# A change to a kernel

A Trainium2 kernel in raw Bass. Each change is traced through the code before it is run; then its result is given, and at the end why.

## The inputs

From the reference program:

~~~python
D_MODEL = 1024
BATCH = 1
SEQ = 512
DEPTH = 1
DEC_BATCH = 8
DEC_SEQ = 4
PAST_LEN = 2048
PAGE_SIZE = 128
MLA_HEADS = 8
Q_LORA = 384
KV_LORA = 256
NOPE_DIM = 128
ROPE_DIM = 64
V_DIM = 128
ROPE_THETA = 10000.0
Q_BLOCK = 128
SSM_HEADS = 32
SSM_HEAD_DIM = 64
D_INNER = SSM_HEADS * SSM_HEAD_DIM
SSM_GROUPS = 4
HEADS_PER_GROUP = SSM_HEADS // SSM_GROUPS
D_STATE = 128
CONV_W = 4
CONV_DIM = D_INNER + 2 * SSM_GROUPS * D_STATE
SSD_BLOCK = 128
N_MEM = 256
MEM_HEADS = 4
MEM_HEAD_DIM = 256
MEM_WIDTH = MEM_HEADS * MEM_HEAD_DIM
D_FF = 4 * D_MODEL
N_BRANCH = 3
ALPHA = (2 * DEPTH) ** 0.25
BETA = (8 * DEPTH) ** -0.25
LN_EPS = 1e-5
RMS_EPS = 1e-6
IN_SIZES = (Q_LORA, KV_LORA, ROPE_DIM, D_INNER, CONV_DIM, SSM_HEADS, MEM_WIDTH, N_BRANCH * D_MODEL)
D_IN = Q_LORA + KV_LORA + ROPE_DIM + D_INNER + CONV_DIM + SSM_HEADS + MEM_WIDTH + N_BRANCH * D_MODEL
kernel_name = "hybrid_mla_ssd_mem_decoder_step"
F32 = jnp.float32
~~~

The reference program's inputs, by name, type and shape:

~~~text
x_prompt: float32 [1, 512, 1024]
x_sample: float32 [8, 4, 1024]
mem_prompt: float32 [1, 256, 1024]
cache_ckv: float32 [160, 128, 256]
cache_krope: float32 [160, 128, 64]
page_table: int32 [8, 16]
cache_mem_k: float32 [8, 256, 4, 256]
cache_mem_v: float32 [8, 256, 4, 256]
state_ssm: float32 [8, 32, 64, 128]
state_conv: float32 [8, 3, 3072]
w_in: float32 [1024, 9952]
q_norm_g: float32 [384]
w_uq: float32 [384, 8, 192]
kv_norm_g: float32 [256]
w_uk: float32 [256, 8, 128]
w_uv: float32 [256, 8, 128]
conv_w: float32 [4, 3072]
conv_b: float32 [3072]
dt_bias: float32 [32]
a_log: float32 [32]
d_skip: float32 [32]
ssm_norm_g: float32 [2048]
w_mem_k: float32 [1024, 4, 256]
w_mem_v: float32 [1024, 4, 256]
b_gate: float32 [3072]
w_o_mla: float32 [1024, 1024]
w_o_ssm: float32 [2048, 1024]
w_o_mem: float32 [1024, 1024]
w_out: float32 [1024, 1024]
ln1_g: float32 [1024]
ln1_b: float32 [1024]
w_up: float32 [1024, 4096]
b_up: float32 [4096]
w_down: float32 [4096, 1024]
b_down: float32 [1024]
ln2_g: float32 [1024]
ln2_b: float32 [1024]
~~~

## The kernel

This version passes the check below. Parts that the changes do not touch are left out, as marked.

~~~python
import numpy as np
from contextlib import ExitStack
P = 128
D_MODEL, SEQ, DEC_BATCH, DEC_SEQ = 1024, 512, 8, 4
PAGE, N_PAGES, N_POOL = 128, 16, 160
MLA_HEADS, Q_LORA, KV_LORA, NOPE, ROPE, V_DIM = 8, 384, 256, 128, 64, 128
SSM_HEADS, HEAD_DIM, GROUPS, D_STATE, CONV_W = 32, 64, 4, 128, 4
D_INNER = SSM_HEADS * HEAD_DIM
CONV_DIM = D_INNER + 2 * GROUPS * D_STATE
N_MEM, MEM_HEADS, MEM_DIM = 256, 4, 256
D_FF = 4 * D_MODEL
ALPHA = 2 ** 0.25
LN_EPS, RMS_EPS = 1e-5, 1e-6
THETA = 10000.0
NS = DEC_BATCH * DEC_SEQ
NS3 = 3 * NS
T = SEQ + NS
HT = T // 2
KC = D_MODEL // P
NB = SEQ // P
HG = SSM_HEADS // GROUPS
# ... lines 22 to 24 left out
NC = CONV_DIM // P
# ... lines 26 to 30 left out
FC = D_FF // P
RING = 4
BLOCK = 1024
# ... lines 34 to 55 left out
def constants():
# ... lines 57 to 80 left out
    half = ROPE // 2
    pos = np.concatenate([np.arange(SEQ), np.tile(N_PAGES * PAGE + np.arange(DEC_SEQ), DEC_BATCH)])
    inv = (np.float32(THETA) ** (-np.arange(half, dtype=np.float32) / half)).astype(np.float32)
# ... lines 84 to 93 left out
class Count:
    def __init__(self, sem, start=0):
        self.sem, self.k = sem, start
    def next(self, n=1):
        self.k += n
        return self.k
    def value(self):
        return self.k
# ... lines 102 to 115 left out
MERGE_SPLIT = 2 * (KC - 1)
# ... lines 117 to 147 left out
              "mg_ready", "x_read"]
SEMAPHORES += [f"{n}_in_slot{i}" for n in ("keys", "rows") for i in range(4)]
SEMAPHORES += [f"x{c}_loaded" for c in range(KC // 2)]
SEMAPHORES += [f"cum{i}_loaded" for i in range(2)]
# ... lines 152 to 158 stand in the diff
    import concourse.bass as bass
    F, R, I32 = mybir.dt.float32, mybir.dt.float32r, mybir.dt.int32
    ACT, ALU, AX = mybir.ActivationFunctionType, mybir.AluOpType, mybir.AxisListType
    MUL, ADD, SUB, MAX, MIN = ALU.mult, ALU.add, ALU.subtract, ALU.max, ALU.min
    with ExitStack() as ctx:
        def sb(name, cols, dt=F, rows=P):
            return ctx.enter_context(nc.sbuf_tensor(name, [rows, cols], dt))
        with ExitStack() as whole_weights:
            ring = whole_weights.enter_context(nc.sbuf_tensor("ring", [P, RING * BLOCK], F))
# ... lines 168 to 172 left out
        with ExitStack() as whole_x:
            xt = whole_x.enter_context(nc.sbuf_tensor("xt", [P, KC * T], F))
# ... lines 175 to 178 left out
        mark = sb("mark", 2, F, 1)
# ... lines 180 to 182 left out
        with ExitStack() as until_merged:
            def early(name, cols):
                return until_merged.enter_context(nc.sbuf_tensor(name, [P, cols], F))
# ... lines 186 to 189 left out
        with ExitStack() as for_merge:
            for_merge.enter_context(nc.sbuf_tensor("under_low", [P, (D_INNER // P + KC) * T + M_LOW_AT], F))
            m_low = for_merge.enter_context(nc.sbuf_tensor("m_low", [P, KC * T], R))
        ROUNDED_AT, ROUNDED = 18016, 6320
        with ExitStack() as rounded_work:
            rounded_work.enter_context(nc.sbuf_tensor("under_rounded", [P, (D_INNER // P + KC) * T + ROUNDED_AT], F))
            rounded = rounded_work.enter_context(nc.sbuf_tensor("rounded", [P, ROUNDED], R))
        with ExitStack() as high_parts:
            high_parts.enter_context(nc.sbuf_tensor("under_work", [P, (D_INNER // P + KC) * T], F))
# ... lines 199 to 201 left out
        f_parts = sb("f_parts", 2 * FC // 2 * T + 4 * BLOCK, R)
        acc = [ctx.enter_context(nc.psum_tensor(f"acc{a}", [P, 2, 512], F)) for a in range(2)]
        bank = [ctx.enter_context(nc.psum_tensor(f"bank{a}", [P, 512], F)) for a in range(4)]
        def C(name):
            at, n = _C[name]
            return cst[:, at:at + n]
        def V(name, j=0):
            at, n = _V[name]
            return vecs[:, at + j:at + j + 1]
        def chunks(tensor, n):
            return tensor[:, 0:n * T].rearrange("p (c t) -> p c t", t=T)
        X, BR, AT = chunks(xt, KC), chunks(branch, D_INNER // P), chunks(attended, KC)
# ... lines 214 to 221 left out
        sem = {name: ctx.enter_context(nc.semaphore(name)) for name in SEMAPHORES}
        class Counts:
# ... lines 224 to 226 left out
            def next(self, name, n=1):
                return self.of[name].next(n)
            def value(self, name):
                return self.of[name].value()
            def skip(self, name, n=1):
                self.of[name].next(n)
# ... lines 233 to 321 left out
        stats = [k(4) for _ in range(NB)]
# ... lines 323 to 385 left out
        M_SCALE = MEM_DIM ** -0.5
# ... lines 387 to 389 left out
        X0_H, X0_L = (f_parts[:, X0_AT + i * KC * T:X0_AT + (i + 1) * KC * T].rearrange("p (c t) -> p c t", t=T)
# ... lines 391 to 393 left out
        MG_H, MG_L = chunks(mg_parts, KC), chunks(x_parts, 2 * KC)[:, KC:2 * KC, :]
        k = Carver(f_parts, 2 * FC // 2 * T + 4 * BLOCK)
        HALF_F = FC // 2
        hid_h, hid_l = (k(HALF_F * T).rearrange("p (c t) -> p c t", t=T) for _ in range(2))
# ... lines 398 to 408 stand in the diff
        k = Carver(attended, KC * T)
        relu, square = [k(T) for _ in range(2)], [k(T) for _ in range(2)]
        k = Carver()
# ... lines 412 to 417 stand in the diff
        block = ctx.enter_context(nc.Block())
        @block.gpsimd
        def _(pool):
            pool.memset(mark[0:1, 0:1], 0.0).then_inc(sem["acc0_free"], CREDIT["acc0_free"])
            pool.memset(act_mark[0:1, 0:1], 0.0).then_inc(sem["acc1_free"], CREDIT["acc1_free"])
            for i, name in enumerate(("blocks_begun", "keys_used", "rows_used", "split_begun")):
                pool.memset(grant[0:1, i:i + 1], 0.0).then_inc(sem[name], CREDIT[name])
            t = Counts(pool, {})
            for g in range(GROUPS):
# ... lines 427 to 429 left out
                pool.tensor_tensor(c_mask, C_[:, SEQ:T].rearrange("p (o t) -> p o t", o=1).broadcast_to([P, DEC_BATCH,
                        NS]), C("bmask").rearrange("p (b t) -> p b t", t=NS), MUL).then_inc(sem["c_masked"], 1)
# ... lines 432 to 457 left out
                pool.tensor_tensor(sq_sum, zc[0], zc[2], ADD).then_inc(sem["sq_added"], 1)
# ... lines 459 to 475 left out
            for b in range(DEC_BATCH):
                pool.wait_ge(sem["mem_used"], DEC_BATCH + b - 3)
                pool.tensor_tensor(q_b[b % 4], ms_prob_t.rearrange("p b (h n) -> p (b h) n", n=NS), C("bmask")[:,
                        b * NS:(b + 1) * NS].rearrange("p (o t) -> p o t", o=1).broadcast_to([P, 8, NS]),
                        MUL).then_inc(sem["q_b_ready"], 1)
            def split_block(i):
                s, (hi, lo) = (SPLIT_FROM + i) % RING, split_of(i)
                pool.wait_ge(sem["hi_ready"], t.next("hi_ready"))
                pool.tensor_tensor(lo, ring[:, s * BLOCK:(s + 1) * BLOCK], hi.bitcast(F),
                        SUB).then_inc(sem["split_ready"], 1)
# ... lines 486 to 507 stand in the diff
        @block.sync
        def _(sp):
            block_at = Count(None)
            def load(n=1):
                for _ in range(n):
                    at = block_at.value()
                    s = at % RING
                    if at >= SPLIT_FROM + RING:
                        sp.wait_ge(sem["split_ready"], HEAD_SPLIT + at - RING - SPLIT_FROM + 1)
                    elif at == SPLIT_FROM + RING - 1:
                        sp.wait_ge(sem["split_begun"], CREDIT["split_begun"] + 1)
                    elif at >= RING:
                        sp.wait_ge(sem["blocks_begun"], CREDIT["blocks_begun"] + at - RING + 2)
# ... lines 521 to 523 left out
            def load_cum(pair):
                g, hp = pair // GC, pair % GC
                if pair >= 2:
                    sp.wait_ge(sem["y_ready"], pair - 1)
# ... lines 528 to 531 left out
            def load_cum_s(g):
                if g:
                    sp.wait_ge(sem["y_s_ready"], g)
# ... lines 535 to 583 left out
            def cached_mem(n):
# ... lines 585 to 594 left out
                sp.dma_start(dst, src).then_inc(sem[f"mem_in_slot{i}"], 16)
            load(2)
            sp.wait_ge(sem["keys_used"], CREDIT["keys_used"] + 4 * DEC_BATCH)
            sp.wait_ge(sem["stored"], 4 * 16)
            sp.dma_start(mk, o["mem_k"]).then_inc(sem["mem_loaded"], 16)
            def load_x(*cs):
                for c in cs:
                    sp.dma_start(X[:, c, :], x_t[:, c, :]).then_inc(sem["x0_loaded"], 16)
# ... lines 603 to 620 left out
            load_x(5)
            cached_mem(12), cached_mem(13)
            load()
            load_x(6, 7)
# ... lines 625 to 631 stand in the diff
            t = Counts(act, {"acc0_free": 1, "acc1_free": 1})
            for c in range(1, KC, 2):
                act.dma_start(X[:, c, :], x_t[:, c, :]).then_inc(sem[f"x{c // 2}_loaded"], 16)
            act.dma_start(vecs[:, :], vec).then_inc(sem["const_loaded"], 16)
            act.dma_start(st_conv, conv_state).then_inc(sem["state_and_ids_loaded"], 16)
            act.dma_start(page_ids[:, :], pages).then_inc(sem["state_and_ids_loaded"], 16)
            act.wait_ge(sem["acc1_free"], 1)
            act.wait_ge(sem["const_loaded"], 2 * 16)
            def root(a):
                act.wait_ge(sem["var_ready"], t.next("var_ready"))
                act.activation(a, a, ACT.Ln).then_inc(sem["act_step"], 1)
                act.wait_ge(sem["act_step"], t.next("act_step"))
                act.activation(a, a, ACT.Exp, scale=-0.5).then_inc(sem["rstd_ready"], 1)
                t.skip("rstd_ready")
            def squares(n_sq, *parts):
                for c, of in parts:
                    act.wait_ge(sem["centred"], t.next("centred"))
                    act.activation(n_sq[:, c, of], X[:, c, of], ACT.Square).then_inc(sem["squared"], 1)
            def inverse_std():
                for of in halves:
                    act.wait_ge(sem["var_ready"], t.next("var_ready"))
                    act.activation(inv[:, of], inv[:, of], ACT.Ln, bias=C("eps")).then_inc(sem["act_step"], 1)
# ... lines 654 to 668 stand in the diff
                last = i - (3 if i < GROUP_SPLIT else 2)
                if last >= 0:
                    act.wait_ge(sem["blocks_begun"], CREDIT["blocks_begun"] + SPLIT_AT[last] + 2)
                act.wait_ge(sem[f"weights_in_slot{s}"], 16 * loaded_before(at + 1, s))
                act.activation(w_high_of(i), ring[:, s * BLOCK:(s + 1) * BLOCK], ACT.Copy).then_inc(sem["hi_ready"], 1)
                t.skip("hi_ready")
            def round_chunks(high_parts, whole, cs):
                for c in cs:
                    act.activation(high_parts[c], whole[:, c, :], ACT.Copy).then_inc(sem["rounded"], 1)
            def split_block(i):
                s, (hi, _) = (SPLIT_FROM + i) % RING, split_of(i)
                if i < MERGE_SPLIT + 2:
                    act.wait_ge(sem["split_begun"], CREDIT["split_begun"] + i)
                elif i != MERGE_SPLIT + N_SPLIT[0] + 2:
                    act.wait_ge(sem["split_begun"], CREDIT["split_begun"] + i - 1)
                act.wait_ge(sem[f"weights_in_slot{s}"], t.next(f"weights_in_slot{s}", 16))
                act.activation(hi, ring[:, s * BLOCK:(s + 1) * BLOCK], ACT.Copy).then_inc(sem["hi_ready"], 1)
                act.wait_ge(sem["hi_ready"], t.next("hi_ready"))
            t.skip("acc0_ready"), t.skip("acc0_free")
            act.wait_ge(sem["dt_v"], t.next("dt_v"))
            act.activation(dtw["u"], dtw["abs"], ACT.Exp, scale=-1.0).then_inc(sem["dt_u"], 1)
            act.wait_ge(sem["dt_u"], t.next("dt_u"))
            act.activation(na[:, 0:1], V("alog")[0:SSM_HEADS], ACT.Exp).then_inc(sem["dt_u"], 1)
            act.wait_ge(sem["dt_u"], t.next("dt_u"))
            act.wait_ge(sem["dt_v"], t.next("dt_v"))
            act.activation(dtw["ln"], dtw["w"], ACT.Ln).then_inc(sem["dt_u"], 1)
# ... lines 695 to 744 left out
            for g in range(GROUPS):
# ... lines 746 to 757 left out
                    act.activation(rstd, rstd, ACT.Ln).then_inc(sem["act_step"], 1)
                    act.wait_ge(sem["act_step"], t.next("act_step"))
                    act.activation(rstd, rstd, ACT.Exp, scale=-0.5).then_inc(sem["g_rstd_ready"], 1)
                def decays(h):
# ... lines 762 to 765 left out
                    for c in range(NB):
                        act.activation(toks(d, c), toks(r, c), ACT.Relu, scale=-1.0,
                                bias=cum_tm[:, c, g * HG + h:g * HG + h + 1]).then_inc(sem["act_step"], 1)
                    act.wait_ge(sem["act_step"], t.next("act_step", NB))
# ... lines 770 to 894 left out
                act.wait_ge(sem["acc1_free"], t.value("acc1_free"))
# ... lines 896 to 932 left out
            for b in range(DEC_BATCH):
# ... lines 934 to 948 left out
                act.wait_ge(sem["acc1_ready"], t.next("acc1_ready"))
                act.activation(v2(gates[:, b, :]), accv(1), ACT.Tanh, scale=0.5,
                        bias=bias_of(0, b)).then_inc(sem["acc1_free"], 1)
# ... lines 952 to 960 left out
            for h in range(MEM_HEADS):
                for qb in range(NB):
                    act.wait_ge(sem["max_ready"], t.next("max_ready"))
                    act.activation(m_prob[qb], bank[qb // 2][:, qb % 2 * N_MEM:(qb % 2 + 1) * N_MEM], ACT.Exp,
                            scale=M_SCALE, bias=m_stats[qb][:, 1:2],
# ... lines 966 to 987 left out
            for c in range(KC):
                act.activation(X0_H[:, c, :], X[:, c, :], ACT.Copy).then_inc(sem["rounded"], 1)
# ... lines 990 to 995 left out
            for c in range(KC):
                act.activation(M_L[:, c, :], BR[:, c, :], ACT.Copy).then_inc(sem["rounded"], 1)
            t.skip("rounded", 2 * KC)
            split_block(1)
            act.wait_ge(sem["acc1_ready"], t.value("acc1_ready"))
            for c in range(KC):
                act.wait_ge(sem["low_even"], t.next("low_even", 4 * KC + 1 if c == 0 else 1))
                act.activation(M_H[:, c, :], BR[:, c, :], ACT.Copy).then_inc(sem["high_ready"], 1)
            for j in range(1, KC):
                read_gate(2, j)
                split_block(2 * j)
                if j < KC - 1:
                    split_block(2 * j + 1)
            whole = slice(0, T)
            act.wait_ge(sem["act_over"], 2)
            act.preload_act_table_set(LN_EXP)
            for i in range(1, 6):
                split_block(MERGE_SPLIT + i)
            squares(out_sq, *((c, whole) for c in range(3)))
# ... lines 1015 to 1026 stand in the diff
            squares(down_sq, *((c, whole) for c in range(3)))
            for c in range(3, KC - 1):
                if c > 3:
                    squares(down_sq, (c - 1, whole))
                split_block(last + 2 * c + 2)
# ... lines 1032 to 1038 stand in the diff
            t = Counts(dve, {"acc0_free": 1, "acc1_free": 1})
            dve.wait_ge(sem["const_loaded"], 2 * 16)
            dve.wait_ge(sem["state_and_ids_loaded"], 2 * 16)
            dve.wait_ge(sem["acc0_free"], 1)
            def maxima(pairs, scale, signal):
                for scores, stats in pairs:
                    m = dve.reduce_max(stats[:, 0:1], scores, AX.X)
                m.then_inc(sem["dve_step"], 1)
                dve.wait_ge(sem["dve_step"], t.next("dve_step"))
                for _, stats in pairs:
                    dve.tensor_scalar(stats[:, 1:2], stats[:, 0:1], -scale, None, MUL).then_inc(sem[signal], 1)
            def weights(p, stats, exped, signal):
                dve.wait_ge(sem[exped], t.next(exped))
                dve.reciprocal(stats[:, 3:4], stats[:, 2:3]).then_inc(sem["dve_step"], 1)
                dve.wait_ge(sem["dve_step"], t.next("dve_step"))
                dve.tensor_scalar(p, p, stats[:, 3:4], None, MUL).then_inc(sem[signal], 1)
            def sums(n_sq, prepare, add):
                for c in range(3):
# ... lines 1057 to 1060 left out
                    if c == 1:
                        dve.tensor_tensor(x_sum, X[:, 0, :], X[:, 1, :], ADD).then_inc(sem["partly_summed"], 1)
                        t.skip("partly_summed")
                dve.wait_ge(sem["sums_ready"], t.next("sums_ready"))
                for half, of in enumerate(halves):
                    dve.tensor_scalar(mean[:, of], bank[half][:, 0:HT], 4.0 / D_MODEL, None,
                            MUL).then_inc(sem["shift_read"], 1)
                dve.wait_ge(sem["shift_read"], t.next("shift_read", 2))
                for c in range(3):
                    dve.tensor_tensor(X[:, c, :], X[:, c, :], mean, SUB).then_inc(sem["centred"], 1)
                t.skip("centred", 3)
                prepare(3).then_inc(sem["dve_step"], 1)
                dve.wait_ge(sem["dve_step"], t.next("dve_step"))
                for c in range(3, KC - 1):
                    p = c % 2
                    dve.wait_ge(sem[f"acc{p}_ready"], t.next(f"acc{p}_ready"))
                    dve.tensor_tensor(v2(X[:, c, :]), v2(X[:, c, :]), accv(p), ADD).then_inc(sem["centred"], 1)
                    dve.wait_ge(sem["centred"], t.next("centred"))
                    prepare(c + 1).then_inc(sem[f"acc{p}_free"], 1)
                    dve.wait_ge(sem[f"acc{p}_free"], t.next(f"acc{p}_free"))
                    dve.tensor_tensor(x_sum, X[:, 2, :] if c == 3 else x_sum, X[:, c, :],
                            ADD).then_inc(sem["dve_step"], 1)
                    dve.wait_ge(sem["dve_step"], t.next("dve_step"))
                    for j in range(1, 4) if c == 3 else (c,):
                        dve.wait_ge(sem["squared"], t.next("squared", 2 if j == 1 else 1))
                        dve.tensor_tensor(sq_part, n_sq[:, 0, :] if j == 1 else sq_part, n_sq[:, j, :],
                                ADD).then_inc(sem["partly_summed" if j == KC - 2 else "dve_step"], 1)
# ... lines 1088 to 1094 stand in the diff
                    dve.wait_ge(sem[ready], t.next(ready))
                    dve.tensor_tensor(x7[:, of], x7[:, of], acc[1][:, half, 0:HT], ADD).then_inc(sem["centred"], 1)
                t.skip("centred", 2)
                for half, of in enumerate(halves):
                    dve.wait_ge(sem["norm_summed"], t.next("norm_summed"))
                    done = "dve_step" if half else "acc1_free"
                    dve.tensor_scalar(delta[:, of], bank[half][:, 0:HT], 1.0 / D_MODEL, None,
# ... lines 1102 to 1104 left out
                            op1=MUL).then_inc(sem["dve_step"], 1)
                    dve.wait_ge(sem["dve_step"], t.next("dve_step"))
                    dve.scalar_tensor_tensor(out=inv[:, of], in0=bank[2 + half][:, 0:HT], scalar=1.0 / D_MODEL,
                            in1=neg_sq[:, of], op0=MUL, op1=ADD).then_inc(sem["var_ready"], 1)
                t.skip("var_ready", 2), t.skip("squared", 2)
                def recentre(c, of):
                    x = X[:, c, of]
                    dve.tensor_tensor(x, x, delta[:, of], SUB).then_inc(sem["dve_step"], 1)
                    dve.wait_ge(sem["dve_step"], t.next("dve_step"))
                def scale(c, of, own):
                    x = X[:, c, of]
                    if not own:
# ... lines 1117 to 1145 stand in the diff
                    ADD).then_inc(sem["acc0_free"], 1)
            dve.wait_ge(sem["acc0_free"], t.next("acc0_free"))
            dve.scalar_tensor_tensor(out=w["abs"], in0=w["v"], scalar=-1.0, in1=w["v"], op0=MUL,
                    op1=MAX).then_inc(sem["dt_v"], 1)
            dve.wait_ge(sem["dt_v"], t.next("dt_v"))
            dve.wait_ge(sem["dt_u"], t.next("dt_u", 2))
            dve.tensor_scalar(w["w"], w["u"], 1.0, None, ADD).then_inc(sem["dt_v"], 1)
            dve.wait_ge(sem["dt_v"], t.next("dt_v"))
            dve.tensor_scalar(w["d"], w["w"], -1.0, None, ADD).then_inc(sem["dve_step"], 1)
            dve.wait_ge(sem["dve_step"], t.next("dve_step"))
            dve.tensor_scalar(w["e"], w["d"], 0.0, None, ALU.is_equal).then_inc(sem["dve_step"], 1)
            dve.wait_ge(sem["dve_step"], t.next("dve_step"))
            dve.tensor_tensor(w["d"], w["d"], w["e"], ADD).then_inc(sem["dve_step"], 1)
            dve.wait_ge(sem["dve_step"], t.next("dve_step"))
            dve.reciprocal(w["r"], w["d"]).then_inc(sem["dve_step"], 1)
            dve.wait_ge(sem["dve_step"], t.next("dve_step"))
            dve.tensor_tensor(w["r"], w["r"], w["u"], MUL).then_inc(sem["dve_step"], 1)
            dve.wait_ge(sem["dve_step"], t.next("dve_step"))
            dve.wait_ge(sem["dt_u"], t.next("dt_u"))
            dve.tensor_tensor(w["ln"], w["ln"], w["e"], ADD).then_inc(sem["dve_step"], 1)
            dve.wait_ge(sem["dve_step"], t.next("dve_step"))
            dve.tensor_tensor(w["r"], w["r"], w["ln"], MUL).then_inc(sem["dve_step"], 1)
            dve.wait_ge(sem["dve_step"], t.next("dve_step"))
            dve.tensor_scalar(w["dt"], w["v"], 0.0, None, MAX).then_inc(sem["dve_step"], 1)
            dve.wait_ge(sem["dve_step"], t.next("dve_step"))
            dve.tensor_tensor(w["dt"], w["dt"], w["r"], ADD).then_inc(sem["dve_step"], 1)
            dve.wait_ge(sem["dve_step"], t.next("dve_step"))
            dve.tensor_scalar(na[:, 1:2], na[:, 0:1], -1.0, None, MUL).then_inc(sem["dve_step"], 1)
            dve.wait_ge(sem["dve_step"], t.next("dve_step"))
            dve.tensor_scalar(w["dta"], w["dt"], na[:, 1:2], None, MUL).then_inc(sem["dve_step"], 1)
            dve.wait_ge(sem["dve_step"], t.next("dve_step"))
            dve.tensor_tensor_scan(w["cum"], C("scanmask")[0:SSM_HEADS, :], w["dta"], 0.0, MUL,
                    ADD).then_inc(sem["dve_step"], 1)
            dve.wait_ge(sem["dve_step"], t.next("dve_step"))
# ... lines 1180 to 1184 left out
                dve.tensor_scalar(halved, halved, 0.5, None, MUL).then_inc(sem["dve_step"], 1)
            dve.wait_ge(sem["dve_step"], t.next("dve_step"))
            for j in range(2):
                dve.memset(ext[j][:, 0:3], 0.0)
            dve.wait_ge(sem["dve_step"], t.next("dve_step"))
# ... lines 1190 to 1196 left out
                        DEC_SEQ:EXT_S], 1.0, None, MUL).then_inc(sem["dve_step"], 1)
                dve.wait_ge(sem["dve_step"], t.next("dve_step"))
# ... lines 1199 to 1201 left out
                dve.wait_ge(sem["dve_step"], t.next("dve_step"))
# ... lines 1203 to 1226 left out
                        NB * SSM_HEADS:(NB + 1) * SSM_HEADS]).then_inc(sem["dve_step"], 1)
            dve.wait_ge(sem["dve_step"], t.next("dve_step", 2))
# ... lines 1229 to 1243 left out
                    MUL).then_inc(sem["dve_step"], 1)
            dve.wait_ge(sem["dve_step"], t.next("dve_step"))
# ... lines 1246 to 1249 left out
                    dve.wait_ge(sem["rounded"], t.next("rounded"))
                    dve.tensor_tensor(low[c], whole[:, c, :], high_parts[c].bitcast(F), SUB).then_inc(sem["low_even"], 1)
# ... lines 1252 to 1254 left out
                dve.wait_ge(sem["hi_ready"], t.next("hi_ready"))
                dve.tensor_tensor(ring_parts[:, of], ring[:, of], w_high_of(i).bitcast(F), SUB).then_inc(sem["split_ready"], 1)
# ... lines 1257 to 1324 left out
                        o=1).broadcast_to([NS, HG, NS]), SUB).then_inc(sem["dve_step"], 1)
                dve.wait_ge(sem["dve_step"], t.next("dve_step"))
# ... lines 1327 to 1337 left out
                                P), MUL).then_inc(sem["dve_step"], 1)
                        dve.wait_ge(sem["dve_step"], t.next("dve_step"))
# ... lines 1340 to 1450 left out
            dve.wait_ge(sem["rstd_ready"], t.next("rstd_ready"))
# ... lines 1452 to 1454 left out
            dve.wait_ge(sem["rstd_ready"], t.next("rstd_ready"))
# ... lines 1456 to 1471 left out
                dve.wait_ge(sem["acc1_ready"], t.next("acc1_ready"))
# ... lines 1473 to 1486 left out
                            1.0, None, MUL).then_inc(sem["dve_step"], 1)
                    dve.wait_ge(sem["dve_step"], t.next("dve_step"))
# ... lines 1489 to 1503 left out
                    m.then_inc(sem["dve_step"], 1)
                    dve.wait_ge(sem["dve_step"], t.next("dve_step"))
# ... lines 1506 to 1515 left out
                    dve.memset(q_rot_b, 0.0).then_inc(sem["dve_step"], 1)
                    dve.wait_ge(sem["dve_step"], t.next("dve_step"))
# ... lines 1518 to 1523 left out
                dve.wait_ge(sem["acc1_ready"], t.next("acc1_ready"))
                dve.scalar_tensor_tensor(out=v2(MG[:, h, :]), in0=v2(gate), scalar=1.0, in1=accv(1), op0=ADD,
                        op1=MUL).then_inc(sem["acc1_free"], 1)
# ... lines 1527 to 1532 left out
                dve.wait_ge(sem["dve_step"], t.next("dve_step"))
                dve.reduce_max(s_stat[:, 0:1], bank[0][:, :], AX.X).then_inc(sem["dve_step"], 1)
                dve.wait_ge(sem["dve_step"], t.next("dve_step"))
                dve.reduce_max(s_stat[0:NS, 1:2], s_new, AX.X).then_inc(sem["dve_step"], 1)
                dve.wait_ge(sem["dve_step"], t.next("dve_step"))
                dve.tensor_tensor(s_stat[0:NS, 0:1], s_stat[0:NS, 0:1], s_stat[0:NS, 1:2],
                        MAX).then_inc(sem["dve_step"], 1)
                dve.wait_ge(sem["dve_step"], t.next("dve_step"))
# ... lines 1541 to 1554 left out
                dve.reduce_max(s_top, over(bank[1][0:1, 2 * NS:2 * NS + P]), AX.X).then_inc(sem["dve_step"], 1)
                dve.wait_ge(sem["dve_step"], t.next("dve_step"))
# ... lines 1557 to 1560 left out
                dve.tensor_tensor(s_coef, s_w, bank[1][0:1, 2 * NS + P:2 * NS + 2 * P], MUL).then_inc(sem["dve_step"], 1)
                dve.wait_ge(sem["dve_step"], t.next("dve_step"))
                dve.reduce_sum(s_total, over(s_coef), AX.X).then_inc(sem["dve_step"], 1)
# ... lines 1564 to 1642 left out
            for c in range(KC):
                dve.wait_ge(sem["rounded"], t.next("rounded"))
                dve.tensor_tensor(M_L[:, c, :], BR[:, c, :], M_L[:, c, :].bitcast(F), SUB).then_inc(sem["low_even"], 1)
            for j in range(KC):
                t.skip("acc0_ready"), t.skip("acc0_free")
                dve.wait_ge(sem["acc0_free"], t.value("acc0_free"))
                dve.wait_ge(sem["acc1_ready"], t.next("acc1_ready"))
                dve.scalar_tensor_tensor(out=v2(product), in0=v2(gate), scalar=1.0, in1=accv(1), op0=ADD,
                        op1=MUL).then_inc(sem["acc1_free"], 1)
                dve.wait_ge(sem["acc1_free"], t.next("acc1_free"))
                m, hi = MG[:, j, :], MG_H[:, j, :]
                dve.tensor_tensor(m, m, product, ADD).then_inc(sem["dve_step"], 1)
# ... lines 1655 to 1657 left out
                dve.scalar_tensor_tensor(out=MG_L[:, j, :], in0=m, scalar=0.5, in1=hi.bitcast(F), op0=MUL,
                        op1=SUB).then_inc(sem["mg_ready"], 1)
            def out_of_x(c):
                x = X[:, c, :]
                return dve.scalar_tensor_tensor(out=x, in0=x, scalar=ALPHA, in1=mean, op0=MUL, op1=SUB)
            def out_add(c, p):
                x = v2(X[:, c, :])
                return dve.scalar_tensor_tensor(out=x, in0=x, scalar=ALPHA, in1=accv(p), op0=MUL, op1=ADD)
            def down_of_x(c):
                return dve.tensor_tensor(X[:, c, :], X[:, c, :], mean, SUB)
            def down_add(c, p):
# ... lines 1669 to 1675 stand in the diff
                        dve.wait_ge(sem[f"acc{p % 2}_ready"], t.next(f"acc{p % 2}_ready"))
                        b = vecs[:, bass.ds(i * 4 + (_V["bup"][0] + half * HALF_F + p), 1)]
                        r, q = relu[p % 2], square[p % 2]
                        dve.tensor_scalar(v2(r), accv(p % 2), b, 0.0, ADD, MAX).then_inc(sem[f"acc{p % 2}_free"], 1)
# ... lines 1680 to 1686 left out
                        dve.tensor_tensor(lo, q, hi.bitcast(F), SUB).then_inc(sem["hidden_ready"], 1)
                        t.skip("hidden_ready")
# ... lines 1689 to 1691 left out
                for c in range(KC):
                    x = X[:, c, :]
                    dve.tensor_scalar(x, x, ALPHA, V("bdown", c), MUL, ADD).then_inc(sem["dve_step"], 1)
                    dve.wait_ge(sem["dve_step"], t.next("dve_step"))
# ... lines 1696 to 1702 stand in the diff
            used, splits = Count(None), Count(None)
            def next_block():
                s = (used.next() - 1) % RING
                pe.wait_ge(sem[f"weights_in_slot{s}"], t.next(f"weights_in_slot{s}", 16))
                return ring[:, s * BLOCK:(s + 1) * BLOCK]
            def project(p, x, n_blocks=1, width=HT, between=None, read=None):
# ... lines 1709 to 1735 left out
            def next_split_block():
                s, i = (used.next() - 1) % RING, t.value("split_ready")
                t.skip(f"weights_in_slot{s}", 16)
                pe.wait_ge(sem["split_ready"], t.next("split_ready"))
# ... lines 1740 to 1754 left out
            def shift_sums():
                pe.wait_ge(sem["partly_summed"], t.next("partly_summed"))
                for half, of in enumerate(halves):
                    m = pe.matmul(bank[half][:, 0:HT], C("ones"), x_sum[:, of], start=True, stop=True)
                m.then_inc(sem["sums_ready"], 1)
            def part_sums():
                pe.wait_ge(sem["shift_read"], t.next("shift_read", 2))
                pe.wait_ge(sem["partly_summed"], t.next("partly_summed"))
# ... lines 1763 to 1768 stand in the diff
                for half, of in enumerate(halves):
                    pe.wait_ge(sem["centred"], t.next("centred"))
                    pe.matmul(bank[half][:, 0:HT], C("ones"), X[:, KC - 1, of], start=False, stop=True)
                    pe.wait_ge(sem["squared"], t.next("squared"))
                    m = pe.matmul(bank[2 + half][:, 0:HT], C("ones"), n_sq[:, KC - 1, of], start=False, stop=True)
                    m.then_inc(sem["norm_summed"], 1)
            def products(acc_half, wh, wl, xh, xl, k, kk, last, of):
                for n, (w, x) in enumerate(((wh, xh), (wh, xl), (wl, xh))):
# ... lines 1777 to 1781 left out
            def project_parts(p, xh, xl, n_blocks=1, chunk_ready=None, between=None):
                pe.wait_ge(sem[f"acc{p}_free"], t.next(f"acc{p}_free"))
                for b in range(n_blocks):
                    wh, wl = split_of(splits.next() - 1)
                    pe.wait_ge(sem["split_ready"], t.next("split_ready"))
                    for half, of in enumerate(halves):
                        for k in range(KC):
                            kk = b * KC + k
                            if chunk_ready and half == 0:
                                pe.wait_ge(sem[chunk_ready], t.next(chunk_ready))
                            first, m = products(acc[p][:, half, 0:HT], wh, wl, xh, xl, k, kk, n_blocks * KC - 1, of)
                            if half == 0 and k == 0:
                                first.then_inc(sem["split_begun"], 1)
                            if between and kk == n_blocks * KC - KC // 2 - 1 and half:
                                between()
                        if between and b == n_blocks - 1 and half == 0:
                            m.then_inc(sem["half_ready"], 1)
                m.then_inc(sem[f"acc{p}_ready"], 1)
# ... lines 1800 to 2265 left out
            for c in range(2):
                m = pe.transpose(acc[1][:, 1, c * P:(c + 1) * P], o_m[:, c * P:(c + 1) * P], C("ident"))
            m.then_inc(sem["sample_out"], 1)
            pe.wait_ge(sem["sample_read"], t.next("sample_read"))
            project(1, lambda c: BR[:, c, :])
            for j in range(1, KC):
                project_parts(0, X0_H, X0_L, chunk_ready="low_even" if j == 1 else None)
                project_parts(1, M_H, M_L, chunk_ready="high_ready" if j == 1 else None)
# ... lines 2274 to 2283 stand in the diff
                    project_parts(i % 2, X_H, X_L)
                for c in range(KC):
                    project_parts(c % 2, hid_h, hid_l, 2, chunk_ready="hidden_ready" if c == 0 else None,
                                  between=part_sums if half and c == KC - 1 else None)
                    if half and c == 2:
                        shift_sums()
            last_sums(down_sq)
def lay_out(a):
# ... lines 2292 to 2361 left out
    cs = a["state_conv"].reshape(DEC_BATCH, 3, NC, P)[:, :, order].transpose(3, 2, 0, 1)
# ... lines 2363 to 2405 left out
~~~

## The check

Each version is built for the chip and then run in the instruction-level simulator with its race detector on. The run must end, and the outputs must be finite and agree with the reference within bounds. A version can fail by a data race, a semaphore race, a deadlock, NaN or inf, wrong values, a read of memory that it has not written, or a refusal by the build. The simulator fills memory that was never written with NaN and refuses most reads of bytes that still belong to an earlier tile.

## Change 1, to the kernel above

~~~diff
--- before.py
+++ after.py
@@ -152,7 +152,8 @@
 SEMAPHORES += [f"st{i}_{n}" for i in range(2) for n in ("loaded", "stored")]
 SEMAPHORES += [f"mem_in_slot{i}" for i in range(4)]
 SEMAPHORES += ["q_b_ready", "sums_ready", "norm_summed",
-               "centred", "partly_summed", "shift_read", "half_ready", "recentred", "low_even", "low_odd", "squared", "rounded", "hidden_ready", "hi_ready", "split_ready", "split_begun", "scaled", "biased"]
+               "centred", "partly_summed", "shift_read", "half_ready", "recentred", "low_even", "low_odd", "squared", "rounded", "hidden_ready", "hi_ready", "split_ready", "split_begun", "scaled", "biased",
+               "mean_sq_ready"]
 def program(nc, stream, x_t, mem_t, const, vec, conv_state, ssm_state, pages, ckv_rows, page_cols,
             memk_cols, memv_rows, cum_d, o):
     from concourse import mybir
@@ -398,11 +399,16 @@
         split = [[k(BLOCK) for _ in range(2)] for _ in range(2)]
         THIRD_AT = 12576
         third_out = [f_parts[:, THIRD_AT + i * BLOCK:THIRD_AT + (i + 1) * BLOCK] for i in range(2)]
+        FIRST_UP_AT = KC * T
+        first_up = [f_parts[:, FIRST_UP_AT + i * BLOCK:FIRST_UP_AT + (i + 1) * BLOCK] for i in range(2)]
+        assert FIRST_UP_AT + 2 * BLOCK <= THIRD_AT
         third_up = [mg_parts[:, 4 * T + i * BLOCK:4 * T + (i + 1) * BLOCK] for i in range(2)]
         assert after_heads + 2 * T <= THIRD_AT and THIRD_AT + 2 * BLOCK <= keys_at
         def split_of(i):
             if i < MERGE_SPLIT:
                 return split[i % 2]
+            if i == MERGE_SPLIT + KC + 2:
+                return first_up
             n = (i - MERGE_SPLIT) % 3
             return split[n] if n < 2 else third_out if i <= MERGE_SPLIT + KC else third_up
         X_H, X_L = chunks(x_parts, 2 * KC)[:, 0:KC, :], chunks(x_parts, 2 * KC)[:, KC:2 * KC, :]
@@ -412,6 +418,7 @@
         k.at = mv_at + 2 * 1024
         assert k.at >= 2 * HALF_F * T + 4 * BLOCK
         mean, inv, delta, neg_sq, x_sum, sq_part = (k(T) for _ in range(6))
+        mean_sq = neg_sq
         halves = [slice(0, HT), slice(HT, T)]
         out_sq, down_sq = chunks(work, KC), BR[:, 0:KC, :]
         N_SPLIT = [t * per for name, t, per in PHASES if name in ("out", "up0", "down0", "up1", "down1")]
@@ -486,22 +493,16 @@
                 pool.wait_ge(sem["split_ready"], t.next("split_ready"))
             pool.wait_ge(sem["mem_used"], 2 * DEC_BATCH)
             t.skip("rounded", 5 * KC), t.skip("hi_ready", HEAD_SPLIT), t.skip("split_ready", HEAD_SPLIT)
-            for i in range(MERGE_SPLIT + N_SPLIT[0] + 2):
+            for i in range(MERGE_SPLIT + N_SPLIT[0] + 3):
                 split_block(i)
-            t.skip("var_ready", 2)
-            pool.wait_ge(sem["var_ready"], t.next("var_ready", 2))
-            for c in range(KC):
-                x = X[:, c, halves[1]]
-                pool.tensor_tensor(x, x, delta[:, halves[1]], SUB).then_inc(sem["recentred"], 1)
-            for h, of in enumerate(halves):
+            for of in halves:
                 for c in range(1, KC, 2):
                     pool.wait_ge(sem["rounded"], t.next("rounded", 2))
                     pool.tensor_tensor(X_L[:, c, of], X[:, c, of], X_H[:, c, of].bitcast(F),
                             SUB).then_inc(sem["low_odd"], 1)
-                    if h == 0 and c == 3:
-                        split_block(MERGE_SPLIT + N_SPLIT[0] + 2)
             for i in range(MERGE_SPLIT + N_SPLIT[0] + 3, MERGE_SPLIT + sum(N_SPLIT)):
                 split_block(i)
+            t.skip("var_ready", 4)
             pool.wait_ge(sem["var_ready"], t.next("var_ready", 2))
             for c in range(KC // 2, KC):
                 pool.tensor_tensor(X[:, c, :], X[:, c, :], delta, SUB).then_inc(sem["recentred"], 1)
@@ -625,7 +626,7 @@
             cached_mem(14), cached_mem(15)
             load(sum(n * b for _, n, b in PHASES) - blocks_before("merge_m") - 2)
             for c in range(KC):
-                sp.wait_ge(sem["biased"], 2 * KC + c + 1)
+                sp.wait_ge(sem["biased"], c + 1)
                 sp.dma_start(o["y"][:, c, :], X[:, c, :]).then_inc(sem["stored"], 16)
         @block.scalar
         def _(act):
@@ -654,15 +655,30 @@
                     act.wait_ge(sem["act_step"], t.next("act_step"))
                     act.activation(inv[:, of], inv[:, of], ACT.Exp, scale=-0.5).then_inc(sem["rstd_ready"], 1)
                 t.skip("rstd_ready", 2)
-            def gain_bias(gain, bias, parts, rounded):
+            def mean_square(half):
+                of = halves[half]
+                act.wait_ge(sem["norm_summed"], t.next("norm_summed"))
+                act.activation(mean_sq[:, of], bank[half][:, 0:HT], ACT.Square,
+                        scale=1.0 / D_MODEL).then_inc(sem["mean_sq_ready"], 1)
+            def inverse_of_half(half):
+                of = halves[half]
+                act.wait_ge(sem["var_ready"], t.next("var_ready"))
+                act.activation(inv[:, of], inv[:, of], ACT.Ln, bias=C("eps")).then_inc(sem["act_step"], 1)
+                act.wait_ge(sem["act_step"], t.next("act_step"))
+                act.activation(inv[:, of], inv[:, of], ACT.Exp, scale=-0.5).then_inc(sem["rstd_ready"], 1)
+                t.skip("rstd_ready")
+            def gain_bias_and_rounded(cs, half):
+                of = halves[half]
+                for c in cs:
+                    act.wait_ge(sem["scaled"], t.next("scaled"))
+                    act.activation(X_H[:, c, of], X[:, c, of], ACT.Identity, scale=V("ln1g", c), bias=V("ln1b", c))
+                    act.activation(X[:, c, of], X[:, c, of], ACT.Identity, scale=V("ln1g", c),
+                            bias=V("ln1b", c)).then_inc(sem["rounded"], 1)
+            def gain_bias(gain, bias, parts):
                 for c, of in parts:
                     act.wait_ge(sem["scaled"], t.next("scaled"))
                     act.activation(X[:, c, of], X[:, c, of], ACT.Identity, scale=V(gain, c),
                             bias=V(bias, c)).then_inc(sem["biased"], 1)
-                    if rounded:
-                        act.wait_ge(sem["biased"], t.value("biased") + 1)
-                        act.activation(X_H[:, c, of], X[:, c, of], ACT.Copy).then_inc(sem["rounded"], 1)
-                    t.skip("biased")
             def round_head_block(i):
                 at = SPLIT_AT[i]
                 s = at % RING
@@ -1015,12 +1031,17 @@
             split_block(MERGE_SPLIT + 6)
             for c in range(3, KC - 1):
                 squares(out_sq, (c, whole))
-                if c < 6:
-                    split_block(MERGE_SPLIT + c + 4)
-            squares(out_sq, (7, halves[0]), (7, halves[1]))
-            inverse_std()
-            split_block(MERGE_SPLIT + 10)
-            gain_bias("ln1g", "ln1b", [(c, of) for of in halves for c in range(KC)], True)
+                split_block(MERGE_SPLIT + c + 4)
+            squares(out_sq, (7, halves[0]))
+            mean_square(0)
+            inverse_of_half(0)
+            squares(out_sq, (7, halves[1]))
+            gain_bias_and_rounded((0, 1), 0)
+            mean_square(1)
+            gain_bias_and_rounded((2, 3), 0)
+            inverse_of_half(1)
+            gain_bias_and_rounded(range(4, KC), 0)
+            gain_bias_and_rounded(range(KC), 1)
             last = MERGE_SPLIT + sum(N_SPLIT) - 2 * KC
             for i in range(MERGE_SPLIT + N_SPLIT[0] + 3, last + 8):
                 split_block(i)
@@ -1032,7 +1053,7 @@
                 split_block(last + 2 * c + 3)
             squares(down_sq, (KC - 2, whole), (7, halves[0]), (7, halves[1]))
             inverse_std()
-            gain_bias("ln2g", "ln2b", [(c, whole) for c in range(KC)], False)
+            gain_bias("ln2g", "ln2b", [(c, whole) for c in range(KC)])
             act.wait_ge(sem["stored"], t.next("stored", KC * 16))
         @block.vector
         def _(dve):
@@ -1088,7 +1109,52 @@
                         if j < KC - 2:
                             dve.wait_ge(sem["dve_step"], t.next("dve_step"))
                 t.skip("partly_summed")
-            def normalize(out):
+            def normalize_for_up():
+                items = [(c, half) for half in range(2) for c in range(KC)]
+                def add_last(half):
+                    x7, ready = X[:, KC - 1, halves[half]], "acc1_ready" if half else "half_ready"
+                    dve.wait_ge(sem[ready], t.next(ready))
+                    dve.tensor_tensor(x7, x7, acc[1][:, half, 0:HT], ADD).then_inc(sem["centred"], 1)
+                    t.skip("centred"), t.skip("squared")
+                def stats(half):
+                    of = halves[half]
+                    dve.wait_ge(sem["mean_sq_ready"], t.next("mean_sq_ready"))
+                    t.skip("norm_summed")
+                    dve.scalar_tensor_tensor(out=inv[:, of], in0=bank[2 + half][:, 0:HT], scalar=1.0 / D_MODEL,
+                            in1=mean_sq[:, of], op0=MUL, op1=SUB).then_inc(sem["var_ready"], 1)
+                    t.skip("var_ready")
+                    dve.tensor_scalar(delta[:, of], bank[half][:, 0:HT], 1.0 / D_MODEL, None,
+                            MUL).then_inc(sem["dve_step"], 1)
+                    dve.wait_ge(sem["dve_step"], t.next("dve_step"))
+                def recentre(n):
+                    c, half = items[n]
+                    x = X[:, c, halves[half]]
+                    dve.tensor_tensor(x, x, delta[:, halves[half]], SUB).then_inc(sem["recentred"], 1)
+                add_last(0)
+                stats(0)
+                recentre(0)
+                add_last(1)
+                dve.wait_ge(sem["centred"], t.value("centred"))
+                dve.tensor_copy(mark[0:1, 0:1], mark[0:1, 0:1]).then_inc(sem["acc1_free"], 1)
+                t.skip("acc1_free")
+                recentre(1)
+                dve.wait_ge(sem["rstd_ready"], t.next("rstd_ready"))
+                for n, (c, half) in enumerate(items):
+                    if n + 2 < len(items):
+                        recentre(n + 2)
+                    if n == KC:
+                        dve.wait_ge(sem["rstd_ready"], t.next("rstd_ready"))
+                    x = X[:, c, halves[half]]
+                    dve.wait_ge(sem["recentred"], t.next("recentred"))
+                    dve.tensor_tensor(x, x, inv[:, halves[half]], MUL).then_inc(sem["scaled"], 1)
+                    t.skip("scaled")
+                    if c % 2:
+                        dve.wait_ge(sem["rounded"], t.next("rounded", 1 if n == 1 else 2))
+                        dve.tensor_tensor(X_L[:, c - 1, halves[half]], X[:, c - 1, halves[half]],
+                                X_H[:, c - 1, halves[half]].bitcast(F), SUB).then_inc(sem["low_even"], 1)
+                    if n == 1:
+                        stats(1)
+            def normalize():
                 x7 = X[:, KC - 1, :]
                 for half, of in enumerate(halves):
                     ready = "acc1_ready" if half else "half_ready"
@@ -1117,29 +1183,13 @@
                         dve.wait_ge(sem["recentred"], t.next("recentred"))
                     dve.tensor_tensor(x, x, inv[:, of], MUL).then_inc(sem["scaled"], 1)
                     t.skip("scaled")
-                if out:
-                    for c in range(3):
+                for c in range(3):
+                    recentre(c, slice(0, T))
+                dve.wait_ge(sem["rstd_ready"], t.next("rstd_ready", 2))
+                for c in range(KC):
+                    if c == 3:
                         recentre(c, slice(0, T))
-                    dve.wait_ge(sem["rstd_ready"], t.next("rstd_ready", 2))
-                    for c in range(KC):
-                        if c == 3:
-                            recentre(c, slice(0, T))
-                        scale(c, slice(0, T), c < KC // 2)
-                    return
-                recentre(0, halves[0])
-                recentre(1, halves[0])
-                dve.wait_ge(sem["rstd_ready"], t.next("rstd_ready"))
-                for half, of in enumerate(halves):
-                    for c in range(KC):
-                        if half == 0 and c > 1:
-                            recentre(c, of)
-                        scale(c, of, half == 0)
-                        if c % 2:
-                            dve.wait_ge(sem["rounded"], t.next("rounded", 1 if c == 1 and half == 0 else 2))
-                            dve.tensor_tensor(X_L[:, c - 1, of], X[:, c - 1, of], X_H[:, c - 1, of].bitcast(F),
-                                    SUB).then_inc(sem["low_even"], 1)
-                        if c == KC - 1 and half == 0:
-                            dve.wait_ge(sem["rstd_ready"], t.next("rstd_ready"))
+                    scale(c, slice(0, T), c < KC // 2)
             w = dtw
             dve.wait_ge(sem["acc0_ready"], t.next("acc0_ready"))
             dve.tensor_scalar(v2(w["v"]), accv(0, SSM_HEADS), V("dtb")[0:SSM_HEADS], None,
@@ -1669,7 +1719,7 @@
                 x = v2(X[:, c, :])
                 return dve.tensor_tensor(x, x, accv(p), ADD)
             sums(out_sq, out_of_x, out_add)
-            normalize(False)
+            normalize_for_up()
             for half in range(2):
                 for i in range(HALF_F // 4):
                     for p in range(4):
@@ -1696,7 +1746,7 @@
                     dve.wait_ge(sem[f"acc{c % 2}_ready"], t.next(f"acc{c % 2}_ready"))
                     down_add(c, c % 2).then_inc(sem[f"acc{c % 2}_free"], 1)
                     dve.wait_ge(sem[f"acc{c % 2}_free"], t.next(f"acc{c % 2}_free"))
-            normalize(True)
+            normalize()
         @block.tensor
         def _(pe):
             t = Counts(pe, {})
@@ -1763,6 +1813,19 @@
                 for half, of in enumerate(halves):
                     pe.matmul(bank[half][:, 0:HT], C("ones"), x_sum[:, of], start=True, stop=False)
                     pe.matmul(bank[2 + half][:, 0:HT], C("ones"), sq_part[:, of], start=True, stop=False)
+            def sums_of_half(n_sq, half):
+                of = halves[half]
+                if half == 0:
+                    pe.wait_ge(sem["centred"], t.next("centred", 7))
+                    t.skip("squared", 7)
+                pe.wait_ge(sem["centred"], t.next("centred"))
+                pe.matmul(bank[half][:, 0:HT], C("ones"), X[:, KC - 1, of], start=False, stop=True)
+                pe.wait_ge(sem["squared"], t.next("squared"))
+                m = pe.matmul(bank[2 + half][:, 0:HT], C("ones"), n_sq[:, KC - 1, of], start=False, stop=True)
+                m.then_inc(sem["norm_summed"], 1)
+            def part_and_first_sums():
+                part_sums()
+                sums_of_half(out_sq, 0)
             def last_sums(n_sq):
                 pe.wait_ge(sem["centred"], t.next("centred", 7))
                 t.skip("squared", 7)
@@ -2274,10 +2337,10 @@
             t.skip("low_even", KC)
             project_last_chunk_last(MG_H, MG_L)
             for c in range(2, KC):
-                project_parts(c % 2, MG_H, MG_L, between=part_sums if c == KC - 1 else None)
+                project_parts(c % 2, MG_H, MG_L, between=part_and_first_sums if c == KC - 1 else None)
                 if c == 2:
                     shift_sums()
-            last_sums(out_sq)
+            sums_of_half(out_sq, 1)
             project_pair(X_H, X_L)
             for half in range(2):
                 for i in range(0 if half else 2, HALF_F):
~~~

### Trace

Step 1. Hunks in order.
- New semaphore `mean_sq_ready`.
- `first_up` = f_parts columns 4352..6400; `split_of(MERGE_SPLIT+10)` returns it.
- `mean_sq` aliases `neg_sq`.
- Pool: splits run through +10; recentring of half 1 removed; `var_ready` skip becomes 4.
- SP: the `biased` wait becomes c+1.
- ACT: `mean_square`, `inverse_of_half` and `gain_bias_and_rounded` added; `gain_bias` loses rounding; split +10 moves to c == 6; new order.
- DVE: `normalize_for_up` added; `normalize` keeps only the down form.
- PE: `sums_of_half` and `part_and_first_sums`; half 0 is summed inside out chunk 7.

Step 2. `first_up` bytes. T = 544, so KC*T = 4352 and two blocks of 1024 end at 6400, under THIRD_AT 12576; both asserts hold. The carver assert `k.at >= 2 * HALF_F * T + 4 * BLOCK` suggests that `work` and f_parts share addresses. `out_sq` is work 0..4352, so even then it ends where `first_up` begins, and `mean`, `inv` and the rest lie past 21504. Do merge operands such as X0 still live there? ACT writes hi of +10 after `squares(out_sq, (6, whole))`, which waits `centred` of c = 6; DVE gave that after the ready semaphore of out chunk 6, and PE matmuls complete in program order, so merge reads are over.

Step 3. Who overwrites `first_up` later? In hid_h, columns 4352..6400 are chunks 8 to 11. Block +10 is up chunk 2 (+8 and +9 are chunks 0 and 1). DVE writes hid chunk 8 only after the accumulator of chunk 8 is ready, which PE reaches after chunk 2. The reuse is ordered.

Step 4. Split waits. Block +10 is exempt from `split_begun`, as before; its old buffer was split[1], used by +7, which would have been live at c = 6. The new buffer removes that conflict. Block +9 uses split[0], last used by +6, and waits for MERGE_SPLIT+8 begun, meaning +7 has begun. Out chunk 7 can begin once DVE frees acc1 after c = 5, before ACT needs it. The +10 load waits only for `split_ready` of +6. Later, +13 takes split[1], last used by +7; +11 takes third_up after the out projection. ACT raises `hi_ready` for 7, 8, 9, 10, and Pool consumes 0..10 in that order, then continues at 11.

Step 5. PE inside chunk 7. `between()` fires at kk = 3 of half 1, after `half_ready`. It waits `centred` 7 then 8, and `squared` 8. DVE's 3 + 4 increments make 7; `add_last(0)` needs only `half_ready` and makes 8. ACT does squares c = 6, split +10, then square (7, half 0), its 8th. Neither needs the rest of chunk 7, so no cycle forms. The open sum groups sit in bank[0..3], and the chunk's group in acc[1] half 1 is a different bank; no start flag clears another group.

Step 6. PSUM conflicts. ACT reads bank[0] in `mean_square(0)`. DVE's `stats(0)` waits `mean_sq_ready` before reading bank[2] and bank[0]. PE meanwhile writes acc[1] half 1, and `add_last(0)` reads acc[1] half 0, another bank. Half 1 uses banks 1 and 3 the same way, after `sums_of_half(out_sq, 1)`.

Step 7. Handshake by hand. DVE: `stats(0)`, `recentre(0)`, `add_last(1)` (waits `acc1_ready`), free acc1, `recentre(1)`, first `rstd_ready`. n = 0: recentre 2, scaled 1. n = 1: recentre 3, scaled 2, waits `rounded` +1, low_even, `stats(1)`. ACT: `inverse_of_half(0)`, square (7, half 1) on `centred` 9, gain 0 and 1 on scaled 1 and 2, `mean_square(1)` on `norm_summed` 2. PE needs `centred` 9 and `squared` 9, both already possible. Then n = 2 and 3 feed gain (2, 3), and `inverse_of_half(1)` gives the second `rstd_ready`, wanted at n = 8. At n = 6, `recentre(8)` reads delta half 1, written at n = 1 with a `dve_step` wait. At n = 15 there is no recentre; `rounded` reaches 15, covering item 14. No stall.

Step 8. Early writes into X_H and X_L. MG_L shares X_L's bytes. Is MG_L still being read by PE's half 1? The first `scaled` comes after `add_last(1)` waited `acc1_ready`, so X_H, X_L and Pool's odd chunks all follow the out projection.

Step 9. `gain_bias_and_rounded`: X_H is written from X, then X is overwritten in place; only the second increments. The Trainium skill says that ScalarE's queue is strict FIFO. The first instruction does not produce input for the second, so no read-after-write is open. The printed `maxima` likewise covers several same-engine writes by its last increment. Values: X_H is the rounded affine, X the fp32 affine, and the difference is X_L. DVE at odd n needs item n-1, and `rounded` is then n.

Step 10. acc1 release. `tensor_copy(mark...)` follows a wait on `centred` at its current value, 9, so both reads of acc[1] are complete. `mark` was written by Pool's memset, whose `acc0_free` DVE awaited at its start. One `acc1_free` is given, matching the one formerly tied to delta of half 0.

Step 11. Counters. `recentred`: DVE gives 16 and awaits 16, then Pool's four in down are 17..20, causally later. `var_ready` for Pool: 2 + 2 skipped, then 2 awaited. `squared`: DVE 7 waited plus two skips; PE 7 + 1 + 1. `norm_summed`: DVE skips one per half. `biased`: only the final `gain_bias` raises it, so c+1 is right; a wait in left-out lines cannot be checked.

Step 12. Arithmetic and hazards on statistics. `inv = E[x²] - mean_sq`, with `mean_sq = (sum/D)²`, is the variance; one PSUM input only. Recentring (7, half 0) at n = 5 follows PE's read through `norm_summed`, then `mean_sq_ready`; (7, half 1) at n = 13 follows `stats(1)`. Pool no longer reads delta in this phase.

Step 13. No fault is met. The riskiest access is the unguarded split of block +10 into f_parts 4352..6400, closed by the `centred` wait in `squares(out_sq, (6, whole))`. The early half sums close through `half_ready`. The forecast is a pass, with residual doubt over left-out users of that region, `mark` and `biased`.

Verdict before the run: it passes the check (chance of passing: 85 in 100).

### Result

The version passed the check.

## Why change 1 passed

A near version failed with a data race:

~~~text
PsumBankConflict: PSUM bank conflict (core 0): Activation READ(bank0) and the earlier DVE READ(bank0) both use PSUM bank 4, partitions 0-31, and nothing orders them: the earlier instruction is DVE instruction #1144 and engine Activation is only synchronized with DVE instructions through #1143.
[cut]
~~~

From that version to this one:

~~~diff
--- before.py
+++ after.py
@@ -1119,11 +1119,11 @@
                 def stats(half):
                     of = halves[half]
-                    dve.wait_ge(sem["norm_summed"], t.next("norm_summed"))
-                    dve.tensor_scalar(delta[:, of], bank[half][:, 0:HT], 1.0 / D_MODEL, None,
-                            MUL).then_inc(sem["dve_step"], 1)
                     dve.wait_ge(sem["mean_sq_ready"], t.next("mean_sq_ready"))
+                    t.skip("norm_summed")
                     dve.scalar_tensor_tensor(out=inv[:, of], in0=bank[2 + half][:, 0:HT], scalar=1.0 / D_MODEL,
                             in1=mean_sq[:, of], op0=MUL, op1=SUB).then_inc(sem["var_ready"], 1)
                     t.skip("var_ready")
+                    dve.tensor_scalar(delta[:, of], bank[half][:, 0:HT], 1.0 / D_MODEL, None,
+                            MUL).then_inc(sem["dve_step"], 1)
                     dve.wait_ge(sem["dve_step"], t.next("dve_step"))
                 def recentre(n):
~~~

The place most easily broken is the two readers of one sum bank. When PE raises `norm_summed`, `mean_square(0)` on ScalarE reads `bank[0][:, 0:HT]`, and VectorE must read the same columns to form `delta`.

In the near version VectorE waited only for `norm_summed`, the event that also releases ScalarE, and then read `bank[half]`. Nothing ordered the two reads. The message says exactly this: Activation and DVE both READ bank0, PSUM bank 4, with DVE instruction #1144 unordered. The message names the operand, READ(bank0), and the only read of `bank[half]` among the lines that differ is the `delta` `tensor_scalar`; at half 0 that is `bank[0]`.

The rule is stated by the message and by the Trainium skill's PSUM page: two engines may not access one bank and quadrant together, reads against reads included.

Here `stats` begins with `dve.wait_ge(sem["mean_sq_ready"], t.next("mean_sq_ready"))`. The increment rides on ScalarE's Square itself, so it comes when that read is complete. Both VectorE reads, `bank[2 + half]` and then `bank[half]`, stand after the wait. `mean_square(1)` reads `bank[1]`, another bank, and `stats(1)` waits for the second increment. `t.skip("norm_summed")` keeps the count, and PE's completion is implied because ScalarE waited for it.

The trace in hindsight. The forecast was right. Step 6 decided it: it names ScalarE's read of `bank[0]` and the `mean_sq_ready` wait ahead of both VectorE reads. Step 13 ranked the split of block +10 as the riskiest access, while the near run shows the shared bank read to be a real one. Steps 11 and 13 left doubts about unprinted users of the `first_up` region and of `mark`, and about waits on `biased`; the pass settles them for the simulator. Step 2's shared address for `work` and `f_parts` was inferred from an assert, since the lines placing `work` are left out. A chip run of either version: not run.

When a change lets a second engine read a PSUM bank after the same semaphore that releases the first reader, check that one reader waits until the other's read is complete, as here for an increment carried by that read; two engines' reads of one bank and quadrant need an order too.
